# A change to a kernel

A Trainium2 kernel in raw Bass. Each change is traced through the code before it is run; then its result is given, and at the end why.

## The inputs

From the reference program:

~~~python
D_MODEL = 1024
BATCH = 1
SEQ = 256
DEPTH = 2
DEC_BATCH = 1
DEC_SEQ = 64
PAST_LEN = 512
CHUNK = 64
Q_BLOCK = 128
RET_HEADS = 4
RET_DK = D_MODEL // 16
RET_DV = 2 * RET_DK
DIFF_HEADS = 4
DIFF_DH = D_MODEL // 16
DIFF_DV = 2 * DIFF_DH
D_FF = ((8 * D_MODEL // 3 + 255) // 256) * 256
ROPE_THETA = 10000.0
EPS = 1e-6
N_SUB = 3
RET_QK_W = RET_HEADS * RET_DK
RET_V_W = RET_HEADS * RET_DV
DIFF_QK_W = DIFF_HEADS * 2 * DIFF_DH
DIFF_V_W = DIFF_HEADS * DIFF_DV
IN_SIZES = (RET_QK_W, RET_QK_W, RET_V_W, RET_V_W, DIFF_QK_W, DIFF_QK_W, DIFF_V_W)
D_IN = sum(IN_SIZES)
MIX_W = RET_V_W + DIFF_V_W
kernel_name = "hybrid_retention_diffattn_streaming_step"
_drawn_inputs = setup_inputs
def setup_inputs(seed: int = 0) -> dict:
    key = jax.random.key(seed)
    ks = jax.random.split(key, 20)
    f32 = jnp.float32
    nrm = lambda k, shp, s: jax.random.normal(k, shp, f32) * s
    return {
        "x_prompt": nrm(ks[0], (BATCH, SEQ, D_MODEL), 1.0),
        "x_sample": nrm(ks[1], (DEC_BATCH, DEC_SEQ, D_MODEL), 1.0),
        "cache_k": nrm(ks[2], (DEPTH, DEC_BATCH, PAST_LEN, DIFF_HEADS, 2, DIFF_DH), 1.0),
        "cache_v": nrm(ks[3], (DEPTH, DEC_BATCH, PAST_LEN, DIFF_HEADS, DIFF_DV), 1.0),
        "state_ret": nrm(ks[4], (DEPTH, DEC_BATCH, RET_HEADS, RET_DK, RET_DV), 0.5),
        "c_prompt": nrm(ks[5], (BATCH, D_MODEL), 1.0),
        "c_sample": nrm(ks[6], (DEC_BATCH, D_MODEL), 1.0),
        "w_ada": nrm(ks[7], (DEPTH, D_MODEL, N_SUB * 3 * D_MODEL), 0.5 * D_MODEL ** -0.5),
        "b_ada": nrm(ks[8], (DEPTH, N_SUB * 3 * D_MODEL), 0.01),
        "g_norm": 1.0 + nrm(ks[9], (DEPTH, N_SUB, D_MODEL), 0.01),
        "w_ff_up": nrm(ks[10], (DEPTH, 2, D_MODEL, 2 * D_FF), D_MODEL ** -0.5),
        "w_ff_down": nrm(ks[11], (DEPTH, 2, D_FF, D_MODEL), D_FF ** -0.5),
        "w_in": nrm(ks[12], (DEPTH, D_MODEL, D_IN), D_MODEL ** -0.5),
        "w_out": nrm(ks[13], (DEPTH, MIX_W, D_MODEL), MIX_W ** -0.5),
        "g_qk": 1.0 + nrm(ks[14], (DEPTH, 2, DIFF_DH), 0.01),
        "w_lambda": nrm(ks[15], (DEPTH, 4, DIFF_DH), 0.1),
        "g_sub": 1.0 + nrm(ks[16], (DEPTH, DIFF_DV), 0.01),
    }
def setup_inputs(seed=0):
    import zlib
    import numpy as np
    out = dict(_drawn_inputs(seed))
    spreads = {}
    factors = {'g_norm': 4.153, 'g_qk': 5.415, 'w_lambda': 8.0, 'g_sub': 23.549, 'cache_k': 8.0}
    for name, (base, spread) in spreads.items():
        noise = np.random.default_rng([zlib.crc32(name.encode()), seed]).standard_normal(out[name].shape)
        drawn = base * np.exp(spread * noise) if base else spread * noise
        out[name] = __import__('jax').numpy.asarray(drawn.astype(out[name].dtype))
    for name, factor in factors.items():
        out[name] = (out[name] * factor).astype(out[name].dtype)
    return out
~~~

## The kernel

This version passes the check below. Parts that the changes do not touch are left out, as marked.

~~~python
from contextlib import ExitStack, nullcontext
import concourse.bass as bass
from concourse import mybir
import numpy as np
F32 = mybir.dt.float32
F32R = mybir.dt.float32r
ALU = mybir.AluOpType
ACT = mybir.ActivationFunctionType
AX = mybir.AxisListType
P = 128
EPS = 1e-6
CHUNK = 64
PAST = 512
DEPTH = 2
D = 1024
SEQ = 256
DEC = 64
TOK = SEQ + DEC
KB = D // P
D_FF = 2816
FB = D_FF // P
HEADS = 4
DH = 64
DV = 128
ROWS = [P, P, DEC]
TILE0 = [0, P, SEQ]
GROUPS = [(0, SEQ), (SEQ, TOK)]
UP, DOWN, IN, OUT = FB, KB, 12, 4
S_UP1, S_DOWN1, S_IN, S_OUT = 0, UP, UP + DOWN, UP + DOWN + IN
S_UP2 = S_OUT + OUT
S_DOWN2 = S_UP2 + UP
# ... lines 32 to 37 stand in the diff
ADA_AHEAD = ADA_FIRST - ADA_PE
RQK, RV, RG, DQ, DK, DVAL = range(6)
IN_ORDER = [DK, DQ, DVAL, RQK, RV, RG]
# ... lines 41 to 45 left out
def shape_tables():
# ... lines 47 to 65 left out
    for h in range(HEADS):
        t[:, T_RET + 256 * h:T_RET + 256 * h + 256] = np.where(i >= j, np.exp(g[h] * np.maximum(i - j, 0)), 0.0)
        t[:, T_QDEC + 64 * h:T_QDEC + 64 * h + 64] = np.exp(g[h] * (np.arange(64) + 1.0))[None, :]
        for tile in range(3):
            last = SEQ - 1 - tile * P if tile < 2 else DEC - 1
# ... lines 71 to 79 left out
def encoder(nc, x_prompt, x_sample, cache_k, cache_v, state_ret, c_prompt, c_sample, w_ada, b_ada, g_norm,
# ... lines 81 to 97 left out
    with ExitStack() as ctx:
        def sb(name, shape, dt=F32):
            return ctx.enter_context(nc.sbuf_tensor(name, shape, dt))
        def sem(name):
            return ctx.enter_context(nc.semaphore(name))
        raw = [sb(f"raw{s}", [P, FB * P]) for s in range(2)]
        w_hi = [sb(f"w_hi{s}", [P, FB * P], F32R) for s in range(2)]
        w_lo = [sb(f"w_lo{s}", [P, FB * P], F32R) for s in range(2)]
# ... lines 106 to 132 left out
        f_buf = sb("f_buf", [P, 2, TOK])
        small = sb("small", [P, 64])
        at = (nc.sbuf_base + 31) // 32 * 32
        g_hi = nc.alloc_sbuf_tensor_at("g_hi", [P, FB, TOK], F32R, offset=at)
        g_lo = nc.alloc_sbuf_tensor_at("g_lo", [P, FB, TOK], F32R, offset=at + FB * TOK * 4)
# ... lines 138 to 158 left out
        nat_b = region(2, 512)
# ... lines 160 to 167 left out
        probs_t, q_dec, k_dec = region(2, 5 * P), region(HEADS, DEC), region(3, 256)
        arena = early
        ps = ctx.enter_context(nc.psum_tensor("ps", [P, 8, 512], F32))
# ... lines 171 to 176 stand in the diff
        ada_used = sem("ada_used")
        acc_ready = sem("acc_ready")
# ... lines 179 to 196 left out
        var_ready = sem("var_ready")
        pow_ready = sem("pow_ready")
        minus_half_ready = sem("minus_half_ready")
        hf_ready = sem("hf_ready")
        hh_ready = sem("hh_ready")
# ... lines 202 to 207 stand in the diff
        nat_sq = sem("nat_sq")
        nat_norm = sem("nat_norm")
        nat_cos = sem("nat_cos")
        nat_ready = sem("nat_ready")
# ... lines 212 to 229 left out
        def wait_apart(eng, which, value):
            eng.wait_ge(which, value)
            eng.sem_inc(passed, 1)
# ... lines 233 to 236 left out
        def if_next(eng, l, b):
            return eng.If(l < DEPTH - 1) if b < ADA_FIRST else nullcontext()
# ... lines 239 to 244 stand in the diff
        def block_of(a, i):
            return a[:, i, :] if isinstance(i, int) else a[:, bass.ds(i, 1), :].rearrange("p a b -> p (a b)")
# ... lines 247 to 250 left out
        DIFF_TILES, DIFF_BANK = (1, 0, 2), (7, 0, 7)
        RET_BANK = (0, 1, 0)
# ... lines 253 to 259 left out
        def _(sp):
            for dst, src in ((tab[:], tables), (c_rows[0:8, :], c_prompt.rearrange("b (k p) -> (b k) p", p=P)),
                             (c_rows[8:16, :], c_sample.rearrange("b (k p) -> (b k) p", p=P))):
                sp.dma_start(dst, src).then_inc(const_landed, 16)
            for t in range(3):
# ... lines 265 to 270 stand in the diff
                    sp.dma_start(raw[s % 2][:, dst[0]:dst[1]].rearrange("p (k c) -> p k c", k=dst[2]), src)\
                        .then_inc(raw_landed[s % 2], 16)
            def load_up(l, f, s, i, j):
                load(l, s, j, [((hf * W_STD, (hf + 1) * W_STD, KB),
                                up_d[l, f, :, :, bass.ds(hf * D_FF + i * P, P)]) for hf in range(2)])
            def load_down(l, f, s, m, j):
                load(l, s, j, [((hf * W_DOWN, (hf + 1) * W_DOWN, FB // 2),
                                down_d[l, f, :, hf * (FB // 2):(hf + 1) * (FB // 2), bass.ds(m * P, P)])
                               for hf in range(2)])
            def load_ada(l, b, place, u, j=0):
                sp.wait_ge(ada_used, 4 * (ADA_AHEAD + l * ADA_BLOCKS + place + j) + u + 1)
# ... lines 282 to 308 left out
            def load_in(l, i):
                cb, kh = IN_ORDER[i // 2], i % 2
# ... lines 311 to 313 left out
            for q in range(2 * ADA_PE):
                if q >= 2:
                    sp.wait_ge(first_used, q - 1)
# ... lines 317 to 320 left out
            with sp.Fori(0, DEPTH) as l:
                wait_apart(sp, param_used, l + 1)
                for dst, src in (
# ... lines 324 to 329 left out
                    sp.dma_start(dst, src).then_inc(param_landed, 16)
# ... lines 331 to 333 left out
                wait_apart(sp, acc_turned, ADA_AHEAD + l * ADA_BLOCKS + 10)
                sp.wait_ge(step_done, l * STEPS + S_IN + 2)
                sp.dma_start(scratch, ck_d[l]).then_inc(cache_landed, 16)
                for i in range(2, IN):
                    load_in(l, i)
                for i in range(OUT):
                    if i == 2:
                        sp.wait_ge(step_done, l * STEPS + S_OUT + 2)
                        sp.dma_start(state_in[0:DH], st_d[l]).then_inc(state_landed, 16)
                        sp.dma_start(cache_val, cv_d[l]).then_inc(values_landed, 16)
# ... lines 344 to 350 left out
        def _(pe):
            pe.sem_inc(step_done, 2)
# ... lines 353 to 360 left out
            def sum_squares(count, kb, last=None):
# ... lines 362 to 366 left out
                pe.matmul(out, hi, mlo, start=False, stop=False)
                return pe.matmul(out, lo, mhi, start=False, stop=stop)
# ... lines 369 to 374 stand in the diff
            def turn_acc(l, place, j=0):
                pe.wait_ge(acc_ready, ADA_AHEAD + l * ADA_BLOCKS + place + j + 1)
# ... lines 377 to 380 left out
            def up_step(l, s, j, first):
# ... lines 382 to 387 left out
                if first:
                    half_ready(l, s, j, 1)
                    for k in range(KB):
                        pe.wait_ge(hl_ready, l * 3 * KB + (0 if s == S_UP1 else 2 * KB) + k + 1)
# ... lines 392 to 399 left out
            def down_step(l, s, j, f, first):
                u = s % 2
                banks(l, s, j)
                for hf in range(2):
                    half_ready(l, s, j, hf)
                    for kk in range(FB // 2):
                        k = hf * (FB // 2) + kk
                        if first:
                            pe.wait_ge(g_ready, (l * 2 + f) * FB + k + 3)
# ... lines 409 to 411 left out
            def ffn(l, f, s0):
                sq0 = KB + l * 3 * KB + (0 if f == 0 else 2 * KB)
                bodies, last_up, downs = ada_plan(f)
                def turn_next(block, j=0):
                    if block:
                        with if_next(pe, l, block[0]):
                            turn_acc(l, block[1], j)
                for v in range(4):
                    up_step(l, s0 + v, 0, v == 0)
                turn_next(bodies[0])
                for v in range(4, 8):
                    up_step(l, s0 + v, 0, False)
                turn_next(bodies[0], 1)
                with pe.Fori(0, 3) as j:
                    for v in range(4):
                        up_step(l, s0 + 8 + v, 2 * j, False)
                    turn_next(bodies[1], j)
                for v in (UP - 2, UP - 1):
                    up_step(l, s0 + v, 0, False)
                turn_next(last_up)
                d0 = s0 + UP
                down_step(l, d0, 0, f, True)
                down_step(l, d0 + 1, 0, f, False)
                sum_squares(sq0 + 1, 0)
                turn_next(downs[0])
                for m in range(2, KB):
                    down_step(l, d0 + m, 0, f, False)
                    sum_squares(sq0 + m, m - 1)
                    if m % 2:
                        turn_next(downs[m // 2])
                sum_squares(sq0 + KB, KB - 1)
            def turn(l, n, src, rows, parts=P, blocks=4, bank=None):
# ... lines 444 to 446 left out
                    mm = pe.transpose(ps[0:parts, 6 + n % 2, b * P:b * P + rows], src[0:rows, b * parts:(b + 1) * parts],
                                      ident[0:rows, 0:rows])
# ... lines 449 to 455 stand in the diff
                        k = 4 * kh + 2 * hf + kk
                        if cb == 0:
                            pe.wait_ge(hl_ready, l * 3 * KB + KB + k + 1)
                        o = hf * W_STD + kk * 512
                        for t in range(3):
                            out = ps[0:ROWS[t], 3 * (cb % 2) + t, :]
                            tok = slice(TILE0[t], TILE0[t] + ROWS[t])
# ... lines 463 to 515 left out
            def ret_scores(l):
                wait_apart(pe, banks_free, l * STEPS + S_OUT)
                for h in range(HEADS):
                    if h == HEADS - 1:
                        wait_apart(pe, banks_free, l * STEPS + S_OUT + 2)
# ... lines 521 to 578 left out
            for q in range(2 * ADA_PE):
                b, hf = q // 2, q % 2
# ... lines 581 to 599 left out
            with pe.Fori(0, DEPTH) as l:
# ... lines 601 to 603 left out
                for i in range(IN):
                    in_step(l, i)
                    if i == 4:
                        for t in range(3):
                            wait_apart(pe, nat_ready, l * 9 + t + 1)
# ... lines 609 to 613 left out
                    if i == 7:
                        for t in range(3):
                            wait_apart(pe, nat_ready, l * 9 + 3 + t + 1)
                            turn(l, 7 + t, q_nat[:, t, :], ROWS[t])
                    if i == 10:
                        for t in range(3):
                            wait_apart(pe, nat_ready, l * 9 + 6 + t + 1)
# ... lines 621 to 657 left out
        def _(act):
# ... lines 659 to 661 left out
            for t in range(3):
                act.wait_ge(x_turned, t + 1)
                for half in range(2):
                    last = act.activation(x[:, 4 * half:4 * half + 4, TILE0[t]:TILE0[t] + ROWS[t]],
                                          ps[:, 2 * t + half, :].rearrange("p (b r) -> p b r", b=4)[:, :, 0:ROWS[t]],
                                          ACT.Copy)
                last.then_inc(x_copied, 1)
            act.wait_ge(x_copied, 3)
            def square(count, kb, u):
                act.activation(t_buf[:, u, :], block_of(x, kb), ACT.Square).then_inc(sq_ready, 1)
# ... lines 672 to 679 left out
            def split(l, s, j=0):
                nn = l * (STEPS // 2) + s // 2 + j
                w = half_cols(s)
                act.wait_ge(raw_landed[s % 2], 32 * nn + 32)
                act.wait_ge(step_done, 2 * nn + s % 2 + 1)
                for hf in range(2):
                    act.activation(w_hi[s % 2][:, hf * w:(hf + 1) * w], raw[s % 2][:, hf * w:(hf + 1) * w],
                                   ACT.Copy).then_inc(hi_ready, 1)
            def norm_heads(l, i):
                act.wait_ge(sq_used, ((l * 3 + i) + 1) * KB)
                act.activation(std[:], ps[:, 6, 0:TOK], ACT.Sqrt, bias=eps_col[:]).then_inc(std_ready, 1)
# ... lines 691 to 696 stand in the diff
                nn = l * (STEPS // 2) + s // 2 + j
                act.wait_ge(step_done, 2 * nn + s % 2 + 3)
                act.wait_ge(gf_ready, l * 2 * FB + f * FB + i + 2 * j + 1)
                act.activation(t_buf[:, s % 2, :], ps[:, 2 * (s % 2), 0:TOK], ACT.Silu).then_inc(silu_ready, 1)
            def square_down(l, f, m, j=0):
# ... lines 702 to 704 left out
                act.activation(t_buf[:, m % 2, :], block_of(x, m + 2 * j), ACT.Square).then_inc(sq_ready, 1)
            def ffn(l, f, s0):
                with act.Fori(0, UP // 2 - 1) as j:
# ... lines 708 to 716 stand in the diff
                        split_down = s0 + UP + u + 2
                        split(l, split_down, j)
                        square_down(l, f, u, j)
                for m in (6, 7):
                    if f == 0:
                        split(l, s0 + UP + m + 2)
                    square_down(l, f, m)
            def copy_turned(l, n, dst):
                act.wait_ge(turned, l * 16 + n + 1)
                parts, blocks, rows = dst.shape
# ... lines 727 to 736 stand in the diff
                for i in range(IN):
                    n, cb, b = l * STEPS + S_IN + i, i // 2, 3 * ((i // 2) % 2)
# ... lines 739 to 747 left out
                    if i == 11:
                        for t in range(3):
                            for part in range(2):
                                copy_turned(l, 10 + 2 * t + part,
                                            rqk_t[0:DH, 4 * part:4 * part + 4, TILE0[t]:TILE0[t] + ROWS[t]])
                    split(l, S_IN + i + 2)
                    if i % 2 == 0:
                        continue
                    kind = IN_ORDER[cb]
                    act.wait_ge(step_done, n + 3)
                    for t in range(3):
                        src = ps[0:ROWS[t], b + t, :]
# ... lines 760 to 766 stand in the diff
                            act.activation(dst[0:ROWS[t], t, :], src, ACT.Silu if kind == RG else ACT.Copy)\
                                .then_inc(copied, 1)
                def exps(n):
                    qt = DIFF_TILES[n // 4]
                    rows, sm = ROWS[qt], 16 * (n % 2)
                    act.wait_ge(max_ready, l * 12 + n + 1)
                    pr = prob_tile(n, rows)
                    for c in range(2):
                        bias = small[0:rows, sm + 4 + c:sm + 5 + c]
                        keys = (qt + 1) * P if qt < 2 else PAST
                        last = act.activation(pr[:, c, 0:keys], ps[0:rows, score_bank(n) + c, 0:keys], ACT.Exp, bias=bias,
                                              scale=DH ** -0.5, accum_out=small[0:rows, sm + 8 + c:sm + 9 + c])
                        if qt == 2:
                            last = act.activation(pr[:, c, PAST:PAST + DEC], ps[0:rows, 2 + c, 0:DEC], ACT.Exp,
                                                  bias=bias, scale=DH ** -0.5,
                                                  accum_out=small[0:rows, sm + 10 + c:sm + 11 + c])
                    last.then_inc(exp_ready, 1)
                def diff_square(i):
# ... lines 785 to 790 left out
                    act.activation(nat_b[0:rows, 0, :], ps[0:rows, DIFF_BANK[i], :], ACT.Square).then_inc(diff_sq, 1)
# ... lines 792 to 799 left out
                act.activation(state_out[0:DH, 0, :], ps[0:DH, 6, :], ACT.Copy).then_inc(state_copied, 1)
                for n in range(12):
# ... lines 802 to 807 left out
                    last = act.activation(probs_t[:, n % 2, 0:full * rows], ps[:, 6, 0:full * rows], ACT.Copy)
                    if qt == 2:
                        last = act.activation(probs_t[0:DEC, n % 2, full * rows:(full + 1) * rows],
                                              ps[0:DEC, 6, full * rows:(full + 1) * rows], ACT.Copy)
                    last.then_inc(p_copied, 1)
# ... lines 813 to 824 left out
                for t in range(3):
                    for half in range(2):
                        act.wait_ge(mix_turned, l * 6 + 2 * t + half + 1)
                        act.activation(h_hi[:, 4 * half:4 * half + 4, TILE0[t]:TILE0[t] + ROWS[t]],
                                       ps[:, 2 * t + half, :].rearrange("p (b r) -> p b r", b=4)[:, :, 0:ROWS[t]],
                                       ACT.Copy).then_inc(mix_hi, 1)
# ... lines 831 to 839 left out
            for t in range(3):
                act.wait_ge(y_turned, t + 1)
                act.activation(x_nat[0:ROWS[t], t, :], ps[0:ROWS[t], 2 * t:2 * t + 2, :].rearrange("p a b -> p (a b)"),
                               ACT.Copy).then_inc(y_copied, 1)
        @block.vector
        def _(dve):
            dve.sem_inc(lo_ready, 4)
            dve.sem_inc(banks_free, 2)
            dve.sem_inc(ada_used, 4)
            dve.sem_inc(param_used, 1)
            dve.sem_inc(gf_ready, 2)
# ... lines 851 to 854 left out
            def split(l, s, j=0):
                nn = l * (STEPS // 2) + s // 2 + j
# ... lines 857 to 863 stand in the diff
                dve.wait_ge(ada_landed[u], 16 * (ADA_AHEAD + l * ADA_BLOCKS + place + j) + 16)
                for kk in range(2):
                    k = 2 * u + kk
                    for g in range(2):
                        c = silu_c[:, 8 * g + k:8 * g + k + 1]
                        if k == 0:
                            last = dve.tensor_scalar(ada_acc[:, g, :], ada_raw[u][:, kk, :], c, None, ALU.mult)
                        else:
                            last = dve.scalar_tensor_tensor(ada_acc[:, g, :], ada_raw[u][:, kk, :], c,
                                                            ada_acc[:, g, :], ALU.mult, ALU.add)
                    if kk == 0:
                        dve.drain()
                last.then_inc(ada_used, 1)
                done = dve.drain()
# ... lines 878 to 884 left out
            def finish_mod(m0, m1):
                dve.drain()
                for g in range(2):
                    dve.tensor_tensor(mod[:, g, m0:m1], mod[:, g, m0:m1], bias_t[:, m0:m1], ALU.add)
                dve.drain()
# ... lines 890 to 898 left out
                dve.drain()
            def norm(l, i, sub):
                dve.wait_ge(std_ready, l * 3 + i + 1)
                dve.reciprocal(rstd[:], std[:])
                dve.drain()
                for kb in range(KB):
                    dve.tensor_tensor(t_buf[:, kb % 2, :], x[:, kb, :], rstd[:], ALU.mult)
                    dve.drain()
                    if kb >= 2:
                        dve.wait_ge(hl_ready, (l * 3 + i) * KB + kb - 1)
                    for g, (a, b) in enumerate(GROUPS):
                        last = dve.tensor_scalar(f_buf[:, kb % 2, a:b], t_buf[:, kb % 2, a:b], mod_col(g, sub, 1, kb),
                                                 mod_col(g, sub, 0, kb), ALU.mult, ALU.add)
                    last.then_inc(hf_ready, 1)
            def gate_up(l, s, j, f, i):
                n = l * 2 * FB + f * FB + i + 2 * j
                dve.wait_ge(silu_ready, n + 1)
                dve.wait_ge(g_ready, n + 1)
                dve.tensor_tensor(f_buf[:, s % 2, :], ps[:, 2 * (s % 2) + 1, 0:TOK], t_buf[:, s % 2, :], ALU.mult)\
                    .then_inc(gf_ready, 1)
                dve.drain().then_inc(banks_free, 1)
            def update(l, s, j, bank, sub, m, mj):
                kb = m + mj if not isinstance(mj, int) else m + mj
                for g, (a, b) in enumerate(GROUPS):
                    xa = x[:, kb, a:b] if isinstance(kb, int) else \
                        x[:, bass.ds(kb, 1), a:b].rearrange("p a b -> p (a b)")
                    last = dve.scalar_tensor_tensor(xa, ps[:, bank, a:b], mod_col(g, sub, 2, kb), xa,
                                                    ALU.mult, ALU.add)
                last.then_inc(x_ready, 1)
            def down_evac(l, f, m, j=0):
                s = (S_DOWN1, S_DOWN2)[f] + m
                nn = l * (STEPS // 2) + s // 2 + j
                dve.wait_ge(step_done, 2 * nn + s % 2 + 3)
                update(l, s, j, 2 * (s % 2), 2 * f, m, 2 * j)
                dve.drain().then_inc(banks_free, 1)
            def ffn(l, f, s0):
                bodies, last_up, downs = ada_plan(f)
                def ada(block, units, j=0):
                    if block:
                        with if_next(dve, l, block[0]):
                            for u in units:
                                ada_unit(l, block[1], u, j)
                def reduce(block, j=0):
                    if block:
                        with if_next(dve, l, block[0]):
                            ada_reduce(l, *block, j)
                for block, n0, n in ((bodies[0], 0, 2), (bodies[1], 2, 3)):
                    with dve.Fori(0, n) as j:
                        for v in range(4):
                            i = 4 * n0 + v
                            ada(block, (v,), j)
                            gate_up(l, s0 + i, 2 * j, f, i)
                            split(l, s0 + i + 2, 2 * j)
                        reduce(block, j)
                    if f == 1 and n0 == 0:
                        finish_mod(64, 72)
                for i in (UP - 2, UP - 1):
                    ada(last_up, (2 * (i % 2), 2 * (i % 2) + 1))
                    gate_up(l, s0 + i, 0, f, i)
                    split(l, s0 + i + 2)
                reduce(last_up)
                with dve.Fori(0, 2) as j:
                    for u in range(2):
                        ada(downs[0], (2 * u, 2 * u + 1), j)
                        down_evac(l, f, u, j)
                        split(l, s0 + UP + u + 2, j)
                    reduce(downs[0], j)
                for m in range(4, KB):
                    block = downs[m // 2]
                    ada(block, (2 * (m % 2), 2 * (m % 2) + 1))
                    down_evac(l, f, m)
                    if f == 0 or m < 6:
                        split(l, s0 + UP + m + 2)
                    if m % 2:
                        reduce(block)
                if f == 0:
                    finish_mod(24, 64)
            def group_sums(dst, sq, n, width):
                dve.tensor_reduce(dst, sq.rearrange("p (n w) -> p n w", n=n), AX.X, ALU.add)
                dve.drain()
                dve.tensor_scalar(dst, dst, width * EPS, None, ALU.add).then_inc(var_ready, 1)
            def power_back(count, dst, factor=None):
                dve.wait_ge(pow_ready, count)
                if factor:
                    dve.tensor_scalar(dst, dst, factor, None, ALU.mult)
                    dve.drain()
            def rotate(dst, src, sin, cosed, interleaved, n):
# ... lines 986 to 990 left out
                dve.tensor_tensor(a(dst), b(src), a(sin), ALU.mult)
                dve.tensor_tensor(b(dst), a(src), b(sin), ALU.mult)
                dve.drain()
# ... lines 994 to 996 left out
                ada_reduce(0, b, b - ADA_FIRST)
            dve.wait_ge(first_turned, 1)
# ... lines 999 to 1004 stand in the diff
                dve.drain()
                dve.tensor_reduce(lam_s[:, 0:2], lam_prod[:], AX.X, ALU.add).then_inc(lam_sums, 1)
                dve.tensor_scalar(gsub_c[:], gsub_rows[:], layer_c[:, 1:2], None, ALU.mult)
                for part in range(2):
                    for t in range(3):
                        g = gqk_rows[:, part, :]
                        dve.scalar_tensor_tensor(rope_c[:, part, t, :], tab[:, T_DC + 64 * t:T_DC + 64 * t + 64],
                                                 DH ** 0.5, g, ALU.mult, ALU.mult)
                        for o in range(2):
                            dve.scalar_tensor_tensor(rope_s[:, part, t, 32 * o:32 * o + 32],
                                                     tab[:, T_DS + 64 * t + 32 * o:T_DS + 64 * t + 32 * o + 32],
                                                     DH ** 0.5, g[:, 32 - 32 * o:64 - 32 * o], ALU.mult, ALU.mult)
                dve.wait_ge(param_turned, l + 1)
                dve.tensor_copy(bias_t[:], ps[:, 7, 0:72])
                dve.tensor_scalar(gain_t[:], ps[:, 7, 72:96], D ** 0.5, None, ALU.mult)
                dve.wait_ge(lam_exp, l + 1)
                dve.tensor_tensor(lam_s[:, 4:5], lam_s[:, 3:4], lam_s[:, 2:3], ALU.subtract)
                dve.drain()
                dve.tensor_tensor(lam_s[:, 5:6], lam_s[:, 4:5], layer_c[:, 0:1], ALU.subtract)
# ... lines 1024 to 1059 stand in the diff
                        for t in range(3):
                            rows = ROWS[t]
                            src = ps[0:rows, b + t, :].rearrange("p (q n w) -> p q n w", q=2, n=HEADS)
# ... lines 1063 to 1070 left out
                            dve.tensor_tensor(rqk_nat[0:rows, t, :], rqk_nat[0:rows, t, :], nat_a[0:rows, t % 2, :],
                                              ALU.add).then_inc(nat_ready, 1)
                            dve.drain()
                    else:
                        wait_apart(dve, copied, l * 9 + {DVAL: 3, RV: 6, RG: 9}[kind])
                    dve.drain().then_inc(banks_free, 1)
                dve.wait_ge(state_landed, 16 * l + 16)
                for t in range(3):
                    rows = ROWS[t]
                    kd = tab[0:rows, T_KDEC + 4 * t:T_KDEC + 4 * t + 4].unsqueeze(2).to_broadcast([rows, HEADS, DH])
                    last = dve.tensor_tensor(k_dec[0:rows, t, :].rearrange("p (n w) -> p n w", n=HEADS),
                                             rqk_nat[0:rows, t, 256:512].rearrange("p (n w) -> p n w", n=HEADS),
                                             kd, ALU.mult)
                last.then_inc(kdec_ready, 1)
# ... lines 1085 to 1092 left out
                dve.tensor_tensor(q_dec[0:DH], rqk_t[0:DH, 0:HEADS, SEQ:TOK],
                                  tab[0:DH, T_QDEC:T_QDEC + 256].rearrange("p (h n) -> p h n", h=HEADS),
                                  ALU.mult).then_inc(ret_decayed, 1)
# ... lines 1096 to 1098 left out
                def ret_scale(t):
                    rows = ROWS[t]
                    power_back(l * 12 + 7 + t, small[0:rows, 40:44], DV ** 0.5)
                    for h in range(HEADS):
                        hv = slice(h * DV, (h + 1) * DV)
                        last = dve.scalar_tensor_tensor(gate_nat[0:rows, t, hv], ps[0:rows, RET_BANK[t], hv],
                                                        small[0:rows, 40 + h:41 + h], gate_nat[0:rows, t, hv],
                                                        ALU.mult, ALU.mult)
                    last.then_inc(ret_out, 1)
# ... lines 1108 to 1111 left out
                def diff_scale(i):
# ... lines 1113 to 1115 left out
                    for h in range(HEADS):
                        hv = slice(h * DV, (h + 1) * DV)
                        last = dve.scalar_tensor_tensor(q_nat[0:rows, qt, hv], ps[0:rows, DIFF_BANK[i], hv],
                                                        small[0:rows, 40 + h:41 + h], gsub_c[0:rows, :],
                                                        ALU.mult, ALU.mult)
                    last.then_inc(diff_out, 1)
                def maxima(n):
                    qt = DIFF_TILES[n // 4]
                    rows, sm = ROWS[qt], 16 * (n % 2)
# ... lines 1125 to 1127 left out
                    if qt < 2:
                        m = tab[0:rows, T_MASK:T_MASK + 64].unsqueeze(1).to_broadcast([rows, 2, 64])
                        last = src[:, :, keys - CHUNK:keys]
                        dve.tensor_tensor(last, last, m, ALU.add)
                        dve.drain()
                    dve.tensor_reduce(small[0:rows, sm:sm + 2], src, AX.X, ALU.max)
                    if qt == 2:
                        dve.tensor_reduce(small[0:rows, sm + 2:sm + 4], ps[0:rows, 2:4, 0:DEC], AX.X, ALU.max)
                        dve.drain()
                        dve.tensor_tensor(small[0:rows, sm:sm + 2], small[0:rows, sm:sm + 2],
                                          small[0:rows, sm + 2:sm + 4], ALU.max)
                    dve.drain()
                    dve.tensor_scalar(small[0:rows, sm + 4:sm + 6], small[0:rows, sm:sm + 2], -DH ** -0.5, None,
                                      ALU.mult).then_inc(max_ready, 1)
                maxima(0)
                for n in range(12):
                    qt, h = DIFF_TILES[n // 4], n % 4
                    rows, sm = ROWS[qt], 16 * (n % 2)
                    keys = (qt + 1) * P if qt < 2 else PAST + DEC
                    dve.wait_ge(exp_ready, l * 12 + n + 1)
                    sums, rec = small[0:rows, sm + 8:sm + 10], small[0:rows, sm + 12:sm + 14]
                    if qt == 2:
                        dve.tensor_tensor(sums, sums, small[0:rows, sm + 10:sm + 12], ALU.add)
                        dve.drain()
                    dve.reciprocal(rec, sums)
                    dve.drain()
# ... lines 1154 to 1156 left out
                    dve.drain()
                    dve.scalar_tensor_tensor(pr[:, 0, 0:keys], pr[:, 1, 0:keys], rec[:, 1:2], pr[:, 0, 0:keys],
                                             ALU.mult, ALU.add).then_inc(p_ready, 1)
                    if n + 1 < 12:
                        maxima(n + 1)
                    if n == 0:
                        dve.wait_ge(state_done, l + 1)
                        for hh in range(HEADS):
                            hv = slice(hh * DV, (hh + 1) * DV)
                            last = dve.scalar_tensor_tensor(state_out[0:DH, 1, hv], state_in[0:DH, hh, :], decay64[hh],
                                                            ps[0:DH, 7, hv], ALU.mult, ALU.add)
                        last.then_inc(state_copied, 1)
                        ret_sums(0)
                    if n == 1:
                        ret_scale(0)
                        dve.drain()
# ... lines 1173 to 1181 left out
                    if n == 7:
                        diff_scale(0)
                        dve.drain()
# ... lines 1185 to 1188 left out
                for t in range(3):
                    for half in range(2):
                        dve.wait_ge(mix_hi, l * 6 + 2 * t + half + 1)
                        tok = slice(TILE0[t], TILE0[t] + ROWS[t])
                        dve.tensor_tensor(h_lo[:, 4 * half:4 * half + 4, tok],
                                          ps[:, 2 * t + half, :].rearrange("p (b r) -> p b r", b=4)[:, :, 0:ROWS[t]],
                                          h_hi[:, 4 * half:4 * half + 4, tok], ALU.subtract).then_inc(mix_lo, 1)
                for i in range(OUT):
                    s = S_OUT + i
                    dve.wait_ge(step_done, l * STEPS + s + 3)
                    for m in range(2):
                        update(l, s, 0, 2 * (s % 2) + m, 1, 2 * i + m, 0)
                    dve.drain().then_inc(banks_free, 1)
                    split(l, s + 2)
                norm(l, 2, 2)
                ffn(l, 1, S_UP2)
# ... lines 1205 to 1210 stand in the diff
                for kb in range(KB):
# ... lines 1212 to 1226 stand in the diff
                pool.tensor_tensor(v, v, minus_half[0:rows, 0:cols.stop - cols.start], ALU.pow).then_inc(pow_ready, 1)
            def store(dst, src, done):
# ... lines 1229 to 1246 stand in the diff
                    r = slice(t * P, (t + 1) * P) if t < 2 else slice(0, DEC)
                    store(kd[l, r, :], k_nat[0:ROWS[t], t, :], out_landed)
                    store(vd[l, r, :], v_nat[0:ROWS[t], t, :], out_landed)
                for n in range(6):
                    if n == 3:
                        wait_apart(pool, state_copied, l * 2 + 2)
                        for part, dst in ((0, sp_d), (1, ss_d)):
                            store(dst[l], state_out[0:DH, part, :].rearrange("p (h e) -> p h e", h=HEADS), out_landed)
# ... lines 1255 to 1261 stand in the diff
                store(dst, x_nat[0:ROWS[t], t, :], y_landed)
            pool.wait_ge(y_landed, 48)
_INS = ["x_prompt", "x_sample", "cache_k", "cache_v", "state_ret", "c_prompt", "c_sample", "w_ada", "b_ada", "g_norm",
        "w_ff_up", "w_ff_down", "w_in", "w_out", "g_qk", "w_lambda", "g_sub"]
_OUTS = [(1, SEQ, D), (1, DEC, D), (DEPTH, 1, SEQ, HEADS, 2, DH), (DEPTH, 1, SEQ, HEADS, DV),
         (DEPTH, 1, HEADS, DH, DV), (DEPTH, 1, DEC, HEADS, 2, DH), (DEPTH, 1, DEC, HEADS, DV),
         (DEPTH, 1, HEADS, DH, DV)]
# ... lines 1269 to 1283 left out
~~~

## The check

Each version is built for the chip and then run in the instruction-level simulator with its race detector on. The run must end, and the outputs must be finite and agree with the reference within bounds. A version can fail by a data race, a semaphore race, a deadlock, NaN or inf, wrong values, a read of memory that it has not written, or a refusal by the build. The simulator fills memory that was never written with NaN and refuses most reads of bytes that still belong to an earlier tile. The race detector takes semaphore waits and drains, with what follows from them, as order. Queue order serves between TensorE's matmuls and transposes, except in the row-tile case below; on another engine it does not order a compute instruction's write after an earlier compute instruction's read, whatever the distance. It also counts as data races, when nothing orders them, two engines on one PSUM bank and 32-partition quadrant, reads included; two matmuls from different row tiles of one tiling mode into one bank and quadrant; and two Pool instructions in which different Q7 cores both read or both write the same 16 partitions, the cores being counted from each operand's start partition. A wait on an engine's compute instruction covers its earlier compute instructions. Most reads of SBUF or PSUM bytes last written under another tensor's name are refused, padding included.

## Change 1, to the kernel above

~~~diff
--- before.py
+++ after.py
@@ -32,6 +32,8 @@
 STEPS = S_DOWN2 + DOWN
 W_STD = 8 * P
 W_DOWN = FB // 2 * P
+W_POOL = 4 * P
+POOL_STEPS = UP + DOWN - 2
 ADA_BLOCKS = 18
 ADA_FIRST = 6
 ADA_PE = 4
@@ -171,6 +173,7 @@
         raw_landed = [sem(f"raw_landed{s}") for s in range(2)]
         hi_ready = sem("hi_ready")
         lo_ready = sem("lo_ready")
+        pool_lo_ready = sem("pool_lo_ready")
         step_done = sem("step_done")
         banks_free = sem("banks_free")
         ada_landed = [sem(f"ada_landed{s}") for s in range(4)]
@@ -202,6 +205,7 @@
         hl_ready = sem("hl_ready")
         silu_ready = sem("silu_ready")
         gf_ready = sem("gf_ready")
+        gh_ready = sem("gh_ready")
         g_ready = sem("g_ready")
         cache_landed, values_landed = sem("cache_landed"), sem("values_landed")
         state_landed = sem("state_landed")
@@ -239,6 +243,11 @@
         def half_cols(s):
             s %= STEPS
             return W_DOWN if S_DOWN1 <= s < S_IN or s >= S_DOWN2 else W_STD
+        def pool_count(l, f, p):
+            return POOL_STEPS + (l * 2 + f) * POOL_STEPS + p - 1
+        def pool_cols(s):
+            s %= STEPS
+            return W_POOL if S_UP1 + 2 <= s < S_IN or s >= S_UP2 + 2 else 0
         def mod_col(g, sub, kind, kb):
             m = (sub * 3 + kind) * KB
             return mod[:, g, bass.ds(m + kb, 1)] if not isinstance(kb, int) else mod[:, g, m + kb:m + kb + 1]
@@ -265,6 +274,10 @@
                 src = x_prompt[0, t * P:(t + 1) * P, :] if t < 2 else x_sample[0]
                 sp.dma_start(x_nat[0:ROWS[t], t, :], src).then_inc(x_landed, 16)
             def load(l, s, j, parts):
+                if not S_IN + 2 <= s < S_UP2 + 2:
+                    f, p = (0, s - S_UP1) if s < S_IN + 2 else (1, s - S_UP2)
+                    last = p - 2 if s >= 2 else s
+                    wait_apart(sp, pool_lo_ready, pool_count(l, f, last) + 2 * j)
                 nn = l * (STEPS // 2) + s // 2 + j
                 wait_apart(sp, lo_ready, 4 * nn + 2 * (s % 2) + 2)
                 for dst, src in parts:
@@ -369,6 +382,9 @@
             def half_ready(l, s, j, hf):
                 nn = l * (STEPS // 2) + s // 2 + j
                 pe.wait_ge(lo_ready, 4 * nn + 2 * (s % 2) + 5 + hf)
+                if hf == 1 and pool_cols(s):
+                    f = 0 if s < S_IN else 1
+                    wait_apart(pe, pool_lo_ready, pool_count(l, f, s - (S_UP1, S_UP2)[f]) + 2 * j)
             def banks(l, s, j):
                 nn = l * (STEPS // 2) + s // 2 + j
                 pe.wait_ge(banks_free, 2 * nn + s % 2 + 1)
@@ -449,7 +465,10 @@
                 mm.then_inc(turned, 1)
             def in_step(l, i):
                 s, cb, kh = S_IN + i, i // 2, i % 2
-                banks(l, s, 0)
+                if cb == 0:
+                    banks(l, s, 0)
+                elif kh == 0:
+                    wait_apart(pe, banks_free, l * STEPS + s)
                 for hf in range(2):
                     half_ready(l, s, 0, hf)
                     for kk in range(2):
@@ -691,6 +710,10 @@
                 for kb in range(KB):
                     act.wait_ge(hf_ready, (l * 3 + i) * KB + kb + 1)
                     act.activation(h_hi[:, kb, :], f_buf[:, kb % 2, :], ACT.Copy).then_inc(hh_ready, 1)
+            def g_head(l, f, i, j=0):
+                n = l * 2 * FB + f * FB + i + 2 * j
+                act.wait_ge(gf_ready, n + 3)
+                act.activation(block_of(g_hi, i + 2 * j), f_buf[:, i % 2, :], ACT.Copy).then_inc(gh_ready, 1)
             def ready_sqrt():
                 act.activation(table_probe[:], eps_col[:], ACT.Sqrt)
             def silu_up(l, s, j, f, i):
@@ -708,9 +731,11 @@
                     for u in range(2):
                         silu_up(l, s0 + u, j, f, u)
                         split(l, s0 + u + 2, j)
+                        g_head(l, f, u, j)
                 for i in (UP - 2, UP - 1):
                     silu_up(l, s0 + i, 0, f, i)
                     split(l, s0 + i + 2)
+                    g_head(l, f, i)
                 ready_sqrt()
                 with act.Fori(0, 3) as j:
                     for u in range(2):
@@ -727,10 +752,11 @@
                 act.activation(dst, ps[0:parts, 6 + n % 2, 0:blocks * P].rearrange("p (b r) -> p b r", b=blocks)
                                [:, :, 0:rows], ACT.Copy).then_inc(turn_copied, 1)
             with act.Fori(0, DEPTH) as l:
+                split(l, 0)
+                split(l, 1)
                 act.wait_ge(lam_sums, l + 1)
                 act.activation(lam_s[:, 2:4], lam_s[:, 0:2], ACT.Exp).then_inc(lam_exp, 1)
-                split(l, 0)
-                split(l, 1)
+                ready_sqrt()
                 norm_heads(l, 0)
                 ffn(l, 0, S_UP1)
                 norm_heads(l, 1)
@@ -760,7 +786,7 @@
                         if kind in (DQ, DK):
                             c = cb * 3 + t
                             if c >= 2:
-                                act.wait_ge(nat_norm, l * 6 + c - 1)
+                                act.wait_ge(var_ready, l * 12 + c - 1)
                             act.activation(nat_b[0:ROWS[t], c % 2, :], src, ACT.Square).then_inc(nat_sq, 1)
                         elif kind != RQK:
                             dst = {DVAL: v_nat, RV: rv_nat, RG: gate_nat}[kind]
@@ -857,7 +883,7 @@
                 w = half_cols(s)
                 for hf in range(2):
                     dve.wait_ge(hi_ready, 4 * nn + 2 * (s % 2) + hf + 1)
-                    cols = slice(hf * w, (hf + 1) * w)
+                    cols = slice(hf * w, (hf + 1) * w - hf * pool_cols(s))
                     dve.tensor_tensor(w_lo[s % 2][:, cols], raw[s % 2][:, cols], w_hi[s % 2][:, cols], ALU.subtract)\
                         .then_inc(lo_ready, 1)
             def ada_unit(l, place, u, j=0):
@@ -999,6 +1025,8 @@
             dve.tensor_copy(mod[:, :, 0:4 * ADA_PE],
                             ps[:, 3, 256:256 + 8 * ADA_PE].rearrange("p (m g) -> p g m", g=2))
             with dve.Fori(0, DEPTH) as l:
+                split(l, 0)
+                split(l, 1)
                 dve.wait_ge(param_landed, 96 * l + 96)
                 lr = lam_rows[:].rearrange("p (a b c) -> p a b c", a=2, b=2)
                 dve.tensor_tensor(lam_prod[:], lr[:, :, 0, :], lr[:, :, 1, :], ALU.mult)
@@ -1024,36 +1052,41 @@
                 dve.drain()
                 dve.drain().then_inc(param_used, 1)
                 finish_mod(0, 24)
-                split(l, 0)
-                split(l, 1)
                 norm(l, 0, 0)
                 ffn(l, 0, S_UP1)
                 norm(l, 1, 1)
                 for i in range(IN):
                     n, cb, b = l * STEPS + S_IN + i, i // 2, 3 * ((i // 2) % 2)
-                    split(l, S_IN + i + 2)
+                    if i not in (2, 4):
+                        split(l, S_IN + i + 2)
                     if i % 2 == 0:
                         dve.drain().then_inc(banks_free, 1)
                         continue
                     kind = IN_ORDER[cb]
                     dve.wait_ge(step_done, n + 3)
                     if kind in (DQ, DK):
+                        def sums(t):
+                            c, sm = cb * 3 + t, 32 + 8 * (t % 2)
+                            dve.wait_ge(nat_sq, l * 6 + c + 1)
+                            group_sums(small[0:ROWS[t], sm:sm + 8], nat_b[0:ROWS[t], c % 2, :], 8, DH)
                         dst, part = (q_nat, 0) if kind == DQ else (k_nat, 1)
+                        sums(0)
                         for t in range(3):
-                            rows, c = ROWS[t], cb * 3 + t
-                            dve.wait_ge(nat_sq, l * 6 + c + 1)
-                            group_sums(small[0:rows, 32:40], nat_b[0:rows, c % 2, :], 8, DH)
-                            power_back(l * 12 + c + 1, small[0:rows, 32:40])
+                            rows, c, sm = ROWS[t], cb * 3 + t, 32 + 8 * (t % 2)
+                            if t < 2:
+                                sums(t + 1)
+                            if t == 2:
+                                split(l, S_IN + i + 3)
+                            power_back(l * 12 + c + 1, small[0:rows, sm:sm + 8])
                             na = nat_a[0:rows, c % 2, :].rearrange("p (n w) -> p n w", n=8)
                             dve.tensor_tensor(na, ps[0:rows, b + t, :].rearrange("p (n w) -> p n w", n=8),
-                                              small[0:rows, 32:40].unsqueeze(2).to_broadcast([rows, 8, DH]), ALU.mult)\
+                                              small[0:rows, sm:sm + 8].unsqueeze(2).to_broadcast([rows, 8, DH]), ALU.mult)\
                                 .then_inc(nat_norm, 1)
                             dve.drain()
                             d = dst[0:rows, t, :].rearrange("p (n w) -> p n w", n=8)
                             s = rope_s[0:rows, part, t, :].unsqueeze(1).to_broadcast([rows, 8, DH])
                             rotate(d, na, s, None, False, c)
                             dve.wait_ge(nat_cos, l * 6 + c + 1)
-                            nb = nat_b[0:rows, c % 2, :].rearrange("p (n w) -> p n w", n=8)
                             dve.tensor_tensor(d, d, cos_buf[0:rows, c % 2, :].rearrange("p (n w) -> p n w", n=8), ALU.add)\
                                 .then_inc(nat_ready, 1)
                     elif kind == RQK:
@@ -1205,6 +1238,7 @@
         @block.gpsimd
         def _(pool):
             pool.sem_inc(g_ready, 2)
+            pool.sem_inc(pool_lo_ready, POOL_STEPS)
             pool.memset(minus_half[:], -0.5).then_inc(minus_half_ready, 1)
             pool.wait_ge(minus_half_ready, 1)
             def norm_tails(l, i):
@@ -1212,15 +1246,27 @@
                     pool.wait_ge(hh_ready, (l * 3 + i) * KB + kb + 1)
                     pool.tensor_tensor(h_lo[:, kb, :], f_buf[:, kb % 2, :], h_hi[:, kb, :], ALU.subtract)\
                         .then_inc(hl_ready, 1)
-            def split_g(l, f):
-                with pool.Fori(0, UP // 2) as j:
+            def split(l, s, j=0):
+                nn = l * (STEPS // 2) + s // 2 + j
+                w = half_cols(s)
+                pool.wait_ge(hi_ready, 4 * nn + 2 * (s % 2) + 2)
+                cols = slice(2 * w - W_POOL, 2 * w)
+                pool.tensor_tensor(w_lo[s % 2][:, cols], raw[s % 2][:, cols], w_hi[s % 2][:, cols], ALU.subtract)\
+                    .then_inc(pool_lo_ready, 1)
+            def g_tail(l, f, i, j=0):
+                pool.wait_ge(gh_ready, l * 2 * FB + f * FB + i + 2 * j + 1)
+                pool.tensor_tensor(block_of(g_lo, i + 2 * j), f_buf[:, i % 2, :], block_of(g_hi, i + 2 * j), ALU.subtract)\
+                    .then_inc(g_ready, 1)
+            def ffn(l, f, s0):
+                with pool.Fori(0, UP // 2 - 1) as j:
                     for u in range(2):
-                        i = 2 * j + u
-                        pool.wait_ge(gf_ready, l * 2 * FB + f * FB + i + 3)
-                        pool.tensor_copy(block_of(g_hi, i), f_buf[:, u, :])
-                        pool.drain()
-                        pool.tensor_tensor(block_of(g_lo, i), f_buf[:, u, :], block_of(g_hi, i), ALU.subtract)\
-                            .then_inc(g_ready, 1)
+                        split(l, s0 + u + 2, j)
+                        g_tail(l, f, u, j)
+                for i in (UP - 2, UP - 1):
+                    split(l, s0 + i + 2)
+                    g_tail(l, f, i)
+                for m in range(DOWN - 2):
+                    split(l, s0 + UP + m + 2)
             def power(l, n, cols, rows):
                 pool.wait_ge(var_ready, l * 12 + n + 1)
                 v = small[0:rows, cols]
@@ -1229,18 +1275,23 @@
                 pool.dma_start(dst, src).then_inc(done, 16)
             with pool.Fori(0, DEPTH) as l:
                 norm_tails(l, 0)
-                split_g(l, 0)
+                ffn(l, 0, S_UP1)
                 norm_tails(l, 1)
                 for c in range(6):
                     t, part = c % 3, (1, 0)[c // 3]
                     rows = ROWS[t]
-                    power(l, c, slice(32, 40), rows)
+                    if t == 0:
+                        power(l, c, slice(32, 40), rows)
+                    if t < 2:
+                        power(l, c + 1, slice(40, 48) if t == 0 else slice(32, 40), ROWS[t + 1])
                     pool.wait_ge(nat_norm, l * 6 + c + 1)
+                    if c >= 2:
+                        wait_apart(pool, nat_ready, l * 9 + c - 1)
                     pool.tensor_tensor(cos_buf[0:rows, c % 2, :].rearrange("p (n w) -> p n w", n=8),
                                        nat_a[0:rows, c % 2, :].rearrange("p (n w) -> p n w", n=8),
                                        rope_c[0:rows, part, t, :].unsqueeze(1).to_broadcast([rows, 8, DH]), ALU.mult)\
                         .then_inc(nat_cos, 1)
-                    pool.wait_ge(nat_ready, l * 9 + c + 1)
+                wait_apart(pool, nat_ready, l * 9 + 6)
                 wait_apart(pool, copied, l * 9 + 3)
                 for t in range(3):
                     kd, vd = (kp_d, vp_d) if t < 2 else (ks_d, vs_d)
@@ -1255,7 +1306,7 @@
                     power(l, 6 + n, slice(40, 44), ROWS[n] if n < 3 else ROWS[DIFF_TILES[n - 3]])
                 pool.wait_ge(out_landed, l * 128 + 128)
                 norm_tails(l, 2)
-                split_g(l, 1)
+                ffn(l, 1, S_UP2)
             for t in range(3):
                 pool.wait_ge(y_copied, t + 1)
                 dst = y_prompt[0, t * P:(t + 1) * P, :] if t < 2 else y_sample[0]
~~~

### Trace

1. Hunks in order.
- Constants: `W_POOL` = 512, `POOL_STEPS` = 22+8-2 = 28. Step bases: S_DOWN1 22, S_IN 30, S_OUT 42, S_UP2 46, S_DOWN2 68, STEPS 76.
- Two semaphores: `pool_lo_ready`, `gh_ready`.
- `pool_count`, `pool_cols` (512 for s in 2..29 and 48..75).
- SP `load`: extra wait on `pool_lo_ready`.
- PE `half_ready`: extra wait for hf 1. `in_step`: looser bank wait.
- ACT: new `g_head` writes `g_hi`; splits 0 and 1 move before the lambda part; a `ready_sqrt` is added; the square waits `var_ready` in place of `nat_norm`.
- DVE: shorter split, splits moved, `small` columns double-buffered (32:40, 40:48).
- Pool: initial inc, `split`, `g_tail`, `ffn`, reordered `power`, later `nat_ready` waits.

2. Pool split counts. The Pool loop runs j = 0..9 with u = 0, 1, so s = 2..21; then 22 and 23; then m = 0..5 gives 24..29. That is 28 increments per ffn, starting from `pool.sem_inc(pool_lo_ready, POOL_STEPS)`. Step p should bring the count to 28+28(2l+f)+p-1, which is `pool_count`. In the PE loop `up_step(l, s0 + 8 + v, 2 * j, ...)` adds 2·2j = 4j, four steps per trip. Counts agree.

3. Columns. For an up step DVE writes 0:1024 and 1024:1536, and Pool writes `slice(2 * w - W_POOL, 2 * w)` = 1536:2048. For a down step w = 1408: DVE reaches 2304, Pool writes 2304:2816. There is no gap or overlap. At s = 22 `half_cols` gives 1408 on all three engines. PE's `half_ready(…, 1)` covers the Pool part. The non-first use in `up_step` is left out.

4. Does SP overwrite `raw` while Pool reads it? Load s replaces step s-2.
- s = 4: last = 2, count 28+56l+1, Pool's step 2 done.
- s = 31: last = 29, count 56+56l, all done.
- s = 0 in layer 1: 27+56 = 83. Step 74 (f = 1, p = 28) needs 28+28+27 = 83. s = 1 gives 84, step 75.
- s = 46, 47 need none, since steps 44, 45 have no Pool part. s = 48 gives p = 2, last = 0, already met.

If a load loop began at s = 0 with j > 0 the value would be too high, and at s = 46 the wait would be missing. The load loops are left out. DVE's and ACT's loops split `s0 + i + 2`, which would match loops starting at s0+2. No printed line shows a fault.

5. Pool's reads and writes in `split`. It waits `hi_ready` ≥ 2s+2, which is both halves. ACT issued those after `raw_landed` and after `step_done` of step s-2, so `raw` and `w_hi` are ready and PE has left `w_lo`. ACT overwrites `w_hi` two steps later only after `step_done`, and PE's step followed `pool_lo_ready`. The operands are SBUF F32/F32R on Pool, like `h_lo`. All start at partition 0, so the Q7 cores never mix partitions.

6. The `g_hi` handover. `g_head` waits `gf_ready` ≥ n+3 (initial 2, so gate_up n is done) and increments `gh_ready`. `g_tail` waits n+1 and increments `g_ready`. `gate_up` n waits `g_ready` ≥ n+1, that is g_tail n-2 done, and with it ACT's read of that `f_buf` slot. PE waits `g_ready`, which carries ACT's write transitively.

Is ACT's write ordered after the earlier users of that region, for example the `k_nat` stores? Pool waits `out_landed`, then `norm_tails` increments `hl_ready`. PE's first up step waits all eight, then `step_done`, then silu, then `gf_ready`, then `g_head`. The order holds. ACT and Pool write under the names `g_hi` and `g_lo` before any read.

7. Deadlock in ffn? ACT runs silu i, split i+2, g_head i. Split i+2 waits for PE step i, already needed by silu. g_head waits gate_up i, which needs silu i and g_tail i-2. Pool runs split i+2 and then g_tail i, the same order as ACT. PE up steps need no `g_ready`. At the end Pool does split 22, g_tail 20, split 23, g_tail 21. ACT's split 23 needs PE step 21, which needs no g data, so down step 22 gets its 22 blocks. No cycle.

8. Moved splits 0 and 1. For layer 0 ACT needs raw 32 landed and `step_done` ≥ 1 (initial 2). SP's `param_used` wait needs l+1, with initial 1 and one more from the previous layer, so SP does not depend on the DVE lines that now come later. For layer 1 ACT waits `step_done` ≥ 77, which is step 74 done. Whether the early PE ada phase borrows `w_hi` is left out; the removed implied order through `lam_sums` would matter only then. `ready_sqrt` reads `eps_col` after the `lam_sums` wait, and earlier `table_probe` writes lie many handshakes back.

9. PE bank wait. `banks_free` starts at 2; value l·76+s means steps through s-3 are evacuated. For cb = 2, s = 34, step 31 (cb 0) is done, the last user of banks 0..2. For cb = 3, s = 36: step 33. For cb = 5, s = 40: step 37. For cb = 1, s = 32: step 29; banks 3..5 were last used by ffn, whose end the `hl_ready` waits at cb = 0, behind DVE's norm, cover. kh = 1 adds to banks its kh = 0 already took. Bank 2 of step 29 at cb = 0 is covered by the `hl_ready` wait behind DVE's norm.

10. DQ/DK pipeline. DVE: sums(0); t = 0: sums(1), power_back; t = 1: sums(2), power_back; t = 2: split, power_back.
- `small` 32:40 is rewritten by sums(2) after t = 0's multiply and its `dve.drain()`. 40:48 waits likewise for t = 1's drain.
- Pool: power 0 at 32:40, power 1 at 40:48, cos 0, power 2 at 32:40, cos 1, cos 2. Power 1 needs `var_ready` 2, which DVE gives before waiting on `pow_ready` 1. Power 2 needs sums(2), after `nat_cos` 1, which Pool has issued. No cycle.
- ACT square c = 2 waits `var_ready` ≥ 1. That increment follows reduce and drain, so `nat_b[0]` has been read. c = 5 needs 4, which is sums(0) of DQ.
- PSUM bank b+t: DVE's read follows `pow_ready`, `var_ready`, `nat_sq`, hence ACT's read.

11. `cos_buf` and `nat_a`. Pool cos c ≥ 2 waits `nat_ready` ≥ l·9+c-1, the add of c-2. DVE rewrites `nat_a[c%2]` after `nat_cos` c-1 and the drain in `rotate`. The final `nat_ready` ≥ l·9+6 precedes the stores.

12. DVE's early split. At i = 1 it splits S_IN+4, skipped at i = 2; at i = 3 it splits S_IN+6, skipped at i = 4. The `lo_ready` order stays. S_IN+4 needs ACT's split at i = 2, after the c = 2 square, whose `var_ready` is already given, and PE step S_IN+2, whose low part came at i = 0 and whose bank wait ends at step 29. S_IN+6 needs PE step 34, whose low part came at i = 1 and whose bank wait was met at the end of i = 1. PE's turns after step 34 wait for `nat_ready` 3. It closes.

13. Weighing. No printed line gives a race, a cycle or a count mismatch. The riskiest new access is ACT's write of `g_hi` over reused space, closed by the `out_landed`–`hl_ready`–`step_done`–`gf_ready` chain. The remaining doubt is the left-out load loops and the early PE phase. The forecast is a pass.

Verdict before the run: it passes the check (chance of passing: 82 in 100).

### Result

The version passed the check.

## Why change 1 passed

A near version failed with a data race:

~~~text
RaceCondition: Single-core race (core 0)
WRITE(raw0) without proper synchronization with prior op READ(raw0) which is Pool instruction #19, but this WRITE is only synchronized with Pool instructions through #17. The current op is SDMA packets on HWDGE queue of SP (qSPDynamicHW) engines 0,1,2,3,4,5,6,7,8,9,10,11,12,13,14,15 (#45 on engine 0).
Prior Instruction I-10269 :  PL TensorTensor wait:S[hi_ready]>=R[Pool_tmp_10266] out=[dt.float32r@w_lo0_set+1536:[[2816, 128], [1, 512]]] in=[dt.float32@raw0_set+1536:[[2816, 128], [1, 512]], dt.float32r@w_hi0_set+1536:[[2816, 128], [1, 512]]] op=AluOpType.subtract  update:S[pool_lo_ready]++1
[cut]
~~~

From that version to this one:

~~~diff
--- before.py
+++ after.py
@@ -277,6 +277,6 @@
                 if not S_IN + 2 <= s < S_UP2 + 2:
                     f, p = (0, s - S_UP1) if s < S_IN + 2 else (1, s - S_UP2)
-                    if p >= 4 or s < 2:
-                        wait_apart(sp, pool_lo_ready, pool_count(l, f, p - 2) + 2 * j)
+                    last = p - 2 if s >= 2 else s
+                    wait_apart(sp, pool_lo_ready, pool_count(l, f, last) + 2 * j)
                 nn = l * (STEPS // 2) + s // 2 + j
                 wait_apart(sp, lo_ready, 4 * nn + 2 * (s % 2) + 2)
~~~

The delicate place is the refill of `raw`. Before the change DVE was its only low-part reader, so the `lo_ready` wait in `load` sufficed. Now Pool reads columns 1536:2048 of an up step and signals only `pool_lo_ready`, so SP needs a second wait.

The passing lines are `last = p - 2 if s >= 2 else s` and `pool_count(l, f, last) + 2 * j`. With base s = 2 and j = 2 the load is for step 6, last is 0, and the wait is 27 + 4 = 31 in layer 0. That is the increment of Pool's split of step 4, the slot's previous user.

The near version guarded the wait with `if p >= 4 or s < 2`. A load traced with base p of 2 or 3 then gets no Pool wait on any trip. Its message fits: an SP DMA writes raw0 while a Pool read at column 1536, an even up step's share, is not covered. Its register-valued `hi_ready` wait does not single out a load, since every wait computed from `l` in the layer loop takes a register. The column does: loads with base p of 4 or more have the same wait in both versions, and step 74's Pool share starts at column 2304, so what remains is a looped load with base p = 2, though the load loops are not printed.

The rule is the check's: semaphore waits and drains count as order.

The near version's s < 2 branch also waited for less: layer 1, s = 0 would wait for 81 where step 74 gives 83 (not run), but that load writes columns 0:2048 and step 74's Pool share starts at column 2304.

On a chip. No chip run of this version is shown, and a pass in the simulator leaves that open.

The trace in hindsight. Step 4 decided it: it asked whether SP overwrites `raw` under Pool's read and recounted the waits 29, 83 and 84, which hold.

Step 4 left the load loops open. The pass rules out a harmful base there, such as a looped load from s = 0 with too high a wait. Step 8's doubt about an early PE phase borrowing `w_hi` also rested on left-out lines; the simulator reported nothing there.

Step 13 ranked the `g_hi` write as riskiest, while the near version broke at the `raw` refill of step 4.

To carry over. To carry over, when part of a staging buffer's reading moves to another engine with its own semaphore, check that every refill of the bytes that engine read waits on that semaphore too, or on one whose increment follows from such a wait, loads traced once with a small base and repeated by a loop included, and recount the wait at the layer wrap.
